# A change to a kernel

A Trainium2 kernel in Tile. Each change is traced through the code before it is run; then its result is given, and at the end why.

## The inputs

From the reference program:

~~~python
D_MODEL = 1024
BATCH = 1
SEQ = 256
DEPTH = 2
CHUNK = 64
QBLOCK = 64
N_EVEN = (DEPTH + 1) // 2
N_ODD = DEPTH // 2
A_HEADS = 8
A_HEAD_DIM = 64
A_WIDTH = A_HEADS * A_HEAD_DIM
IDX_HEADS = 16
IDX_DIM = 64
TOPK_MAX = 256
REL_BUCKETS = 32
REL_MAX_DIST = 128
B_GROUPS = 8
B_GROUP_DIM = 64
B_WIDTH = B_GROUPS * B_GROUP_DIM
B_CHUNK = 128
C_HEADS = 8
C_KEY_DIM = 128
C_VAL_DIM = 128
C_WIDTH = C_HEADS * C_VAL_DIM
D_FF = 2816
CONV_WIDTH = 3
EPS = 1e-6
AB_SPLITS = (A_WIDTH, A_WIDTH, A_WIDTH, IDX_HEADS * IDX_DIM, IDX_DIM, IDX_HEADS, B_WIDTH, B_WIDTH)
AB_IN = sum(AB_SPLITS)
C_SPLITS = (C_HEADS * C_KEY_DIM, C_HEADS * C_KEY_DIM, C_WIDTH, C_WIDTH)
C_IN = sum(C_SPLITS)
F32 = jnp.float32
DEPTH_2 = 1
DELTA_HEAD_DIM = 128
DELTA_WIDTH = D_MODEL // 2
N_DELTA_HEADS = DELTA_WIDTH // DELTA_HEAD_DIM
SHORT_CONV = 5
POOL_WINDOWS = (2, 4, 8, 16)
N_POOL_GROUPS = len(POOL_WINDOWS)
POOL_WIDTH = D_MODEL - DELTA_WIDTH
POOL_GROUP_DIM = POOL_WIDTH // N_POOL_GROUPS
def setup_inputs(seed=0):
    out = dict(first_inputs(seed))
    for name, value in second_inputs(seed + 1).items():
        if name != "x":
            out[name + "_2"] = value
    return out
def setup_inputs(seed=0):
    import zlib
    import numpy as np
    out = dict(_drawn_inputs(seed))
    spreads = {}
    factors = {'ab_b_s': 4.099,
     'norm_mix_w_2': 3.061,
     'head_norm_w_2': 6.738,
     'pool_scale_2': 3.982,
     'norm_ffn_w_2': 4.169,
     'norm_final_w_2': 2.833}
    for name, (base, spread) in spreads.items():
        noise = np.random.default_rng([zlib.crc32(name.encode()), seed]).standard_normal(out[name].shape)
        drawn = base * np.exp(spread * noise) if base else spread * noise
        out[name] = __import__('jax').numpy.asarray(drawn.astype(out[name].dtype))
    for name, factor in factors.items():
        out[name] = (out[name] * factor).astype(out[name].dtype)
    return out
~~~

## The kernel

This version passes the check below. Parts that the changes do not touch are left out, as marked.

~~~python
from contextlib import ExitStack
import numpy as np
import concourse.bass as bass
import concourse.tile as tile
from concourse import mybir
F32 = mybir.dt.float32
F32R = mybir.dt.float32r
U8 = mybir.dt.uint8
AF = mybir.ActivationFunctionType
OP = mybir.AluOpType
AX = mybir.AxisListType
PSUM = bass.MemoryType.PSUM
DRAM = bass.MemoryType.DRAM
D = 1024
S = 256
# ... lines 16 to 21 left out
CAP = 32
def constants():
# ... lines 24 to 49 left out
    rows = np.concatenate([np.concatenate(inv), (t % 64 != 0).astype(np.float32), np.arange(CAP) + 1.0]).astype(np.float32)[None, :]
    return {"c_base": base, "c_levels": levels, "c_onehot": onehot, "c_rows": rows}
class Kernel:
# ... lines 53 to 79 left out
    def gains(self):
        I = self.I
        rows = (I["mix_norm"][0:1, :], I["ffn_norm"][0:1, :], I["mix_norm"][1:2, :], I["ffn_norm"][1:2, :],
                I["final_norm"].rearrange("(a b) -> a b", a=1), I["norm_mix_w_2"], I["norm_ffn_w_2"],
                I["norm_final_w_2"].rearrange("(a b) -> a b", a=1))
        while len(self.gain_rows) < min(self.gain_at + 2, len(rows)):
            g = self.gain.tile([128, D], F32, name="gain")
            self.load(g, self.row_bc(rows[len(self.gain_rows)], D))
# ... lines 88 to 92 left out
    def plan(self):
        I, u = self.I, []
        def cols(w2, c0, n):
            for m0 in range(0, n, 2):
                m1 = min(2, n - m0)
                b = self.blk(w2, 0, 8, c0 + m0 * 128, m1 * 128)
                u.extend((b, 0, 8, m * 128, m * 128 + 128) for m in range(m1))
        def rows(w2, c0, order=(0, 2, 4, 6)):
            for k0 in order[::2]:
                b = self.blk(w2, k0, 4, c0, 512)
                u.extend((b, k, k + 2, 0, 512) for k in (0, 2))
        def ffn(l):
            wu, wd = I["ffn_w_up"][l], I["ffn_w_down"][l]
            pend = None
            for j0 in range(0, NJ, 2):
                va, vb = self.blk(wu, 0, 8, j0 * 128, 256), self.blk(wu, 0, 8, DFF + j0 * 128, 256)
                vd = self.blk(wd, j0, 2, 0, D)
                for jj in range(2):
                    u.extend((b, 0, 8, jj * 128, jj * 128 + 128) for b in (va, vb))
                    if pend:
                        u.append(pend)
                    pend = (vd, jj, jj + 1, 0, D)
            u.append(pend)
        w = I["ab_w_in"][0]
        cols(w, 2560, 1)
        for c in (1536, 2048, 0, 512):
            cols(w, c, 4)
        for c in (1024, 3152, 2640):
            rows(w, c)
        for c, k in ((0, 0), (1, 0), (0, 4), (1, 4)):
            rows(I["ab_w_out"][0], c * 512, (k, k + 2))
        ffn(0)
        w = I["c_w_in"][0]
        for c in (1024, 1536, 0, 512):
            cols(w, c, 4)
        for c in (2048, 2560, 3072, 3584):
            rows(w, c)
        for c, k in ((0, 0), (1, 0), (0, 4), (1, 4)):
            rows(I["c_w_out"][0], c * 512, (k, k + 2))
        ffn(1)
        w = I["w_in_2"][0]
        cols(w, 2048, 1)
        for c in (512, 2064, 1024, 0):
            cols(w, c, 4)
        rows(w, 1536)
        for c, k in ((0, 4), (1, 4), (0, 0), (1, 0)):
            rows(I["w_out_2"][0], c * 512, (k, k + 2))
        self.units, self.pos, self.ready = u, 0, []
    def prepare(self):
        b, k0, k1, c0, c1 = self.units[self.pos + len(self.ready)]
        nc = self.nc
        if "v" not in b:
            self.fetch(b)
        v = b["v"][:, k0:k1, c0:c1]
        h = self.spl.tile([128, 1024], F32R, name="wh")
        l = self.spl.tile([128, 1024], F32R, name="wl")
        hv = h.rearrange("p (k c) -> p k c", k=k1 - k0)
        lv = l.rearrange("p (k c) -> p k c", k=k1 - k0)
        nc.scalar.copy(hv, v)
        self.low.tensor_tensor(lv, v, hv.bitcast(F32), op=OP.subtract)
        self.ready.append((hv, lv))
# ... lines 154 to 169 left out
    def split_x(self, h, l, src):
        self.nc.scalar.copy(h, src)
        self.nc.vector.tensor_tensor(l, src, h.bitcast(F32), op=OP.subtract)
    def xT(self):
        return self.chunks(self.xtp, "xT", 8)
    @staticmethod
# ... lines 176 to 184 left out
    def formA(self, ps, x, k0, first, last):
        wh, wl = self.take(2, 512)
        xh, xl = x
        for u in range(2):
            k = k0 + u
            for t in range(2):
# ... lines 191 to 194 left out
                self.nc.tensor.matmul(ps[t], b, wh[:, u, :], start=False, stop=last and u == 1)
# ... lines 196 to 200 left out
    def formA_steps(self, x, done, order=(0, 2, 4, 6)):
        ps = []
        def step(i):
            if i == 0:
                ps.extend([self.acc(), self.acc()])
            self.formA(ps, x, order[i], i == 0, i == 3)
            if i == 3:
                done(ps)
        return [lambda i=i: step(i) for i in range(4)]
    def transposes(self, parts, ident=None):
        p = self.tp()
        for i, a in enumerate(parts):
            n, m = a.shape[0], a.shape[1]
            self.nc.tensor.transpose(p[:m, i * 128:i * 128 + n], a, (ident or self.ident)[:n, :n])
        return p
# ... lines 216 to 220 left out
    def norm(self, h, g, dst, junk=None):
        nc = self.nc
        r = []
        for t in range(2):
            ss = self.sm.tile([128, 1], F32, name="ss")
            nc.scalar.activation((junk or dst)[t], h[:, t, :], AF.Square, accum_out=ss)
            r.append(self.rstd(ss, 1.0 / D, 1))
# ... lines 228 to 232 left out
    def normT(self, h, g):
        xn = [self.spl.tile([128, D], F32, name="xn", bufs=2) for _ in range(2)]
        return self.turned(xn, self.norm(h, g, xn))
    def turned(self, xn, halves):
        xh, xl = self.xT()
        late = []
        def low():
            a, b, p = late.pop(0)
            self.nc.vector.tensor_tensor(b, p, a.bitcast(F32), op=OP.subtract)
        for t, q in halves:
            p = self.transposes([xn[t][:, (4 * q + j) * 128:(4 * q + j + 1) * 128] for j in range(4)])
# ... lines 244 to 254 left out
            hs = self.h[:, t, c * 512:(c + 1) * 512]
            self.nc.vector.tensor_tensor(hs, hs, ps[t], op=OP.add)
    def out_steps(self, y, segs):
        ps, seen, out = {}, {}, []
        def step(c, k0, i, last):
            if c not in ps:
                ps[c] = [self.acc(), self.acc()]
            self.formA(ps[c], y[k0], i, c not in seen, last)
            seen[c] = True
            if last:
                self.add_h(c, ps[c])
        for n, (c, k0) in enumerate(segs):
            final = all(a != c for a, _ in segs[n + 1:])
            for i in (0, 2):
# ... lines 269 to 282 stand in the diff
            f()
            for g, *a in side.get(i, ()):
                g(*a)
    def setup(self):
        nc, I, per = self.nc, self.I, self.per
        self.h = per.tile([128, 2, D], F32, name="h")
        for t in range(2):
            self.load(self.h[:, t, :], I["x"][0, t * 128:(t + 1) * 128, :])
        base = per.tile([128, 256], F32, name="base")
        self.load(base, I["c_base"][:, :256])
        self.ident, self.flip = base[:, :128], base[:, 128:]
        self.gain_rows, self.gain_at = [], 0
        self.mhalf = per.tile([128, 32], F32, name="mhalf")
        nc.gpsimd.memset(self.mhalf, -0.5)
    def params(self, pool):
        nc, I, per = self.nc, self.I, self.per
        stage = pool.tile([128, 16, 128], F32, name="yb")[:44]
        rows = lambda a: a.rearrange("(a b) -> a b", b=128)
        for l in range(2):
            self.param(stage[:, 4 * l:4 * l + 3, :], I["ffn_conv_w"][l].rearrange("i (a b) -> a i b", b=128))
            self.param(stage[:, 4 * l + 3, :], rows(I["ffn_conv_b"][l]))
        self.param(stage[:12, 8:13, :], I["conv_w_2"][0].rearrange("i (a b) -> a i b", b=128))
        self.param(stage[:4, 13, :], rows(I["pool_scale_2"][0]))
# ... lines 306 to 312 left out
        for i, n in enumerate(("fwd", "bwd")):
# ... lines 314 to 321 left out
        four = lambda p: p.rearrange("p (a c) -> p a c", a=4)
        def conv(l):
            p = self.transposes([stage[:, 4 * l + i, :] for i in range(4)])
            nc.scalar.copy(self.cw[l], four(p)[:, :, :44])
        def first():
            p = self.transposes([stage[:12, 8 + i, :] for i in range(4)])
            nc.vector.tensor_copy(self.cw2[:, 0:4, :], four(p)[:, :, :12])
# ... lines 329 to 349 left out
    def mixer_ab(self):
        nc, I, sm = self.nc, self.I, self.sm
        with ExitStack() as st:
            sp = st.enter_context(self.tc.tile_pool(name="s1", bufs=1))
            wk = st.enter_context(self.tc.tile_pool(name="s1w", bufs=2))
# ... lines 355 to 418 left out
            def pairs(dst, scale=1.0):
                hold = []
                def step(m):
                    if m % 2 == 0:
                        hold.append(self.mm())
                    p = hold[-1]
                    self.formB(p[:, (m % 2) * S:(m % 2 + 1) * S], x)
                    if m % 2 == 1:
                        nc.scalar.activation(dst[:, m - 1:m + 1, :], p.rearrange("p (a c) -> p a c", a=2), AF.Copy,
                                             scale=scale)
                return [lambda m=m: step(m) for m in range(dst.shape[1])]
            iqT = b8()
            side = [lambda: None, index_keys, lambda: None, index_keys_turned]
            side += [lambda i=i: bias_part(i) for i in range(4)] + [lambda i=i: spatial(i) for i in range(3)]
            self.weave(pairs(iqT), side)
# ... lines 434 to 436 left out
            def scores(t, h0, per):
# ... lines 438 to 445 left out
                for e in range(2):
                    rl = wk.tile([128, 512], F32, name="rl")
# ... lines 448 to 457 left out
            def select(t, rounds):
# ... lines 459 to 463 left out
                if rounds[-1] == 7:
                    nc.vector.tensor_scalar(score[t], score[t], GONE, NEG, op0=OP.not_equal, op1=OP.mult)
                    nc.gpsimd.tensor_tensor(bp[t], bias[:, :, S - W:], score[t][:, None, :].to_broadcast([128, 8, W]),
# ... lines 467 to 523 left out
            gv = self.spl.tile([128, D], F32, name="xn", bufs=2).rearrange("p (t c) -> p t c", t=2)
            gu = self.spl.tile([128, D], F32, name="xn", bufs=2).rearrange("p (t c) -> p t c", t=2)
            def gv_done(ps):
                rr = []
                for t in range(2):
                    nc.scalar.activation(gv[:, t, :], ps[t], AF.Gelu_apprx_tanh)
                    ss = sm.tile([128, 1], F32, name="ss")
                    sqj = wk.tile([128, 512], F32, name="rl")
# ... lines 532 to 562 left out
            main = pairs(qT, 0.125) + pairs(kT) + self.formA_steps(x, v_done)
            main += self.formA_steps(x, held.append) + self.formA_steps(x, held.append)
            self.along(main, {
# ... lines 566 to 574 left out
            out = self.out_steps({0: ya, 4: yb}, ((0, 0), (1, 0), (0, 4), (1, 4)))
            self.weave(out[:4], [lambda: None, lambda: mix(0), lambda: mix(1), gated])
# ... lines 577 to 580 left out
    def ffn(self, l):
        nc, I, sm = self.nc, self.I, self.sm
        wu, wd = I["ffn_w_up"][l], I["ffn_w_down"][l]
        with ExitStack() as st:
            wk = st.enter_context(self.tc.tile_pool(name=f"fw{l}", bufs=3))
# ... lines 586 to 595 left out
            def low(yy):
                gh = wk.tile([128, S], F32R, name="gh")
                gl = wk.tile([128, S], F32R, name="gl")
                self.split_x(gh, gl, yy[:, 0, :])
                return gh, gl
            def down(j, gg):
                wh, wl = [a[:, 0, :].rearrange("p (c n) -> p c n", c=2) for a in self.take(1, D)]
# ... lines 603 to 611 left out
            for j in range(NJ + 1):
# ... lines 613 to 617 left out
                if j < NJ:
                    yy = wk.tile([128, 2, S], F32, name="yy")
# ... lines 620 to 633 left out
    def mixer_c(self):
        nc, I, sm = self.nc, self.I, self.sm
        with ExitStack() as st:
            sp = st.enter_context(self.tc.tile_pool(name="s3", bufs=1))
            wk = st.enter_context(self.tc.tile_pool(name="s3w", bufs=2))
# ... lines 639 to 646 left out
            nc.vector.tensor_tensor(lb, lb, lm[:, None, :].to_broadcast([128, 2, 8]), op=OP.subtract)
# ... lines 648 to 650 left out
            nc.vector.tensor_tensor(lb, lb, lm[:, None, :].to_broadcast([128, 2, 8]), op=OP.mult)
            nc.vector.tensor_tensor(lm, lb[:, 0], lb[:, 1], op=OP.add)
            nc.vector.tensor_tensor(lb[:, 0], lm, lb[:, 0], op=OP.subtract)
            ca = sm.tile([128, 2, 8], F32, name="ca", bufs=1)
            nc.vector.tensor_scalar(ca[:, 0], lb[:, 0], -0.5, 0.5, op0=OP.mult, op1=OP.add)
            nc.vector.tensor_tensor(ca[:, 1], lb[:, 0], ca[:, 0], op=OP.add)
            x = self.normT(self.h, g)
            kk = sp.tile([128, 8, S], F32, name="kk")
            bb = sp.tile([128, 8, S], F32, name="bb")
            qq = sp.tile([128, 8, S], F32, name="qq")
            iv = sp.tile([128, 2, D], F32, name="iv")
            gt = sp.tile([128, 2, D], F32, name="gt")
            two = lambda p: p.rearrange("p (a c) -> p a c", a=2)
            def f_done(m, p):
                nc.scalar.activation(kk[:, m - 1:m + 1, :], two(p), AF.Tanh, scale=0.5)
                for mm in (m - 1, m):
# ... lines 667 to 673 stand in the diff
                hold = []
                def step(m):
                    if m % 2 == 0:
                        hold.append(self.mm())
                    p = hold[-1]
                    self.formB(p[:, (m % 2) * S:(m % 2 + 1) * S], x)
                    if m % 2 == 1:
                        done(m, p)
                return [lambda m=m: step(m) for m in range(8)]
            def i_done(c):
                def f(ps):
                    for t in range(2):
                        nc.scalar.copy(iv[:, t, c * 512:(c + 1) * 512], ps[t])
                return f
            def gate_done(c):
                def f(ps):
                    for t in range(2):
                        gts = gt[:, t, c * 512:(c + 1) * 512]
                        nc.scalar.activation(gts, ps[t], AF.Tanh, scale=0.5)
                        nc.vector.scalar_tensor_tensor(gts, gts, 1.0, ps[t], op0=OP.add, op1=OP.mult)
                return f
            four = lambda p: p.rearrange("p (a c) -> p a c", a=4)
            KQ = {}
            def heads(hp):
                hs = slice(2 * hp, 2 * hp + 2)
                return bb[:, hs, :], kk[:, hs, :], qq[:, hs, :]
            def scan(hp):
                for h in (2 * hp, 2 * hp + 1):
                    nc.vector.tensor_tensor_scan(bb[:, h, :], rst, bb[:, h, :], 0.0, OP.mult, OP.add)
            def level(hp, li):
                b2, k2, q2 = heads(hp)
# ... lines 705 to 721 stand in the diff
                    for t in range(2):
                        ts = slice(t * 128, (t + 1) * 128)
                        nc.tensor.matmul(four(p)[:, 2 * i + t, :], a[:, i, ts], b[:, i, ts], start=True, stop=True)
                nc.vector.copy_predicated(at[:, 2 * hp:2 * hp + 2].rearrange("p h t c -> p (h t) c"),
# ... lines 726 to 739 stand in the diff
                def factors():
                    nc.vector.tensor_tensor(KE, KE, k2, op=OP.mult)
                    nc.gpsimd.tensor_tensor(QE, QE, q2, op=OP.mult)
                def neighbours():
                    products(hp, KE, QE, 6)
# ... lines 745 to 751 stand in the diff
            def tiles(hp):
                KE, QE, eb = KQ[hp]
                p = self.tp()
# ... lines 755 to 778 stand in the diff
                p = self.tp()
                for t in range(2):
                    for i in range(2):
                        h = 2 * hp + i
                        hc = slice(h * 128, (h + 1) * 128)
                        oc = four(p)[:, 2 * t + i, :]
                        if t == 0:
                            nc.tensor.matmul(oc, at[:, h, 0, :], iv[:, 0, hc], start=True, stop=True)
                        else:
# ... lines 788 to 805 stand in the diff
                    self.split_x(ys[0][:, i], ys[1][:, i], pv[:, i])
            for f in pairs(f_done):
                f()
            nc.scalar.activation(bb, kk, AF.Ln)
            nc.vector.tensor_scalar(kk, kk, -1.0, 1.0, op0=OP.mult, op1=OP.add)
            qs = pairs(q_done)
# ... lines 812 to 829 stand in the diff
    def norm_norm(self):
        nc, sm = self.nc, self.sm
        g1, g2 = self.gains(), self.gains()
        xn = [self.spl.tile([128, D], F32, name="xn", bufs=2) for _ in range(2)]
        r = []
        for t in range(2):
            ht = self.h[:, t, :]
            s1, s2 = [sm.tile([128, 1], F32, name=n) for n in ("ss", "ss2")]
            nc.scalar.activation(xn[t], ht, AF.Square, accum_out=s1)
            nc.vector.tensor_tensor(ht, ht, g1, op=OP.mult)
            nc.scalar.activation(xn[t], ht, AF.Square, accum_out=s2)
            r1 = self.rstd(s1, 1.0 / D, 1)
            nc.gpsimd.tensor_tensor(s2, s2, r1, op=OP.mult)
            nc.gpsimd.tensor_tensor(s2, s2, r1, op=OP.mult)
            r2 = self.rstd(s2, 1.0 / D, 1, "rboth")
            nc.gpsimd.tensor_tensor(r2, r2, r1, op=OP.mult)
            r.append((r1, r2))
        def halves():
            for t in range(2):
                for q in range(2):
                    c = slice(q * 512, q * 512 + 512)
                    nc.vector.scalar_tensor_tensor(xn[t][:, c], self.h[:, t, c], r[t][1], g2[:, c], op0=OP.mult, op1=OP.mult)
                    yield t, q
        x = self.turned(xn, halves())
# ... lines 854 to 856 left out
    def mixer_d(self):
        nc, I, sm = self.nc, self.I, self.sm
        with ExitStack() as st:
            sp = st.enter_context(self.tc.tile_pool(name="s5", bufs=1))
            wk = st.enter_context(self.tc.tile_pool(name="s5w", bufs=2))
# ... lines 862 to 867 left out
            four = lambda a: a.rearrange("p (h c) -> p h c", h=4)
# ... lines 869 to 877 left out
            def qkv(first, dst):
                def silu(m):
                    d2 = dst[0][:, m:m + 2, :]
                    th = wk.tile([128, 2, S], F32, name="W1", bufs=3)
                    nc.scalar.activation(th, d2, AF.Tanh, scale=0.5)
                    nc.vector.scalar_tensor_tensor(d2, th, 1.0, d2, op0=OP.add, op1=OP.mult)
                def step(m):
                    if m == 0:
                        dst.append(sp.tile([128, 4, S], F32, name="kT" if first == 4 else "vT"))
                    if m < 4:
                        p = self.mm()
                        self.low = nc.gpsimd
                        self.formB(p[:, :S], x)
                        self.low = nc.vector
                    if m == 2 or m == 4:
                        silu(m - 2)
                    if m < 4:
                        conv(p[:, :S], first + m, dst[0][:, m, :])
                return [lambda m=m: step(m) for m in range(5)]
            def to_tokens(src, dst, t):
                p = self.transposes([src[:, h, t * 128:(t + 1) * 128] for h in range(4)])
                nc.scalar.copy(dst[:, t], four(p))
# ... lines 900 to 906 left out
            def rates(i):
# ... lines 908 to 911 left out
                elif i == 1:
# ... lines 913 to 915 left out
                    nc.vector.tensor_tensor(xa, ab[:, :, :, 0, :], dtb[:, None, :, :].to_broadcast([128, 2, 2, 4]), op=OP.add)
# ... lines 917 to 920 left out
                elif i == 2:
# ... lines 922 to 928 left out
                    nc.gpsimd.tensor_tensor(ax, ee, ax, op=OP.subtract)
                    nc.gpsimd.tensor_scalar(xa, xa, 0.0, None, op0=OP.max)
                elif i == 3:
# ... lines 932 to 936 left out
                    nc.gpsimd.tensor_tensor(gg, ln, nea[:, None, :, :].to_broadcast([128, 2, 2, 4]), op=OP.mult)
# ... lines 938 to 948 left out
            def keys(i):
                if i < 2:
                    to_tokens(kT[0], kt, i)
                    sq = wk.tile([128, 4, 128], F32, name="ov")
                    nc.scalar.activation(sq, kt[:, i], AF.Square)
                    nc.vector.tensor_reduce(ssk[:, 4 * i:4 * i + 4], sq, axis=AX.X, op=OP.add)
                elif i == 2:
                    rk = self.rstd(ssk, 0.25, 8)
                    nc.gpsimd.tensor_scalar(rk, rk, 0.5, None, op0=OP.mult)
                    for t, e in ((0, nc.vector), (1, nc.gpsimd)):
                        e.tensor_tensor(kt[:, t], kt[:, t], rk[:, 4 * t:4 * t + 4, None].to_broadcast([128, 4, 128]), op=OP.mult)
                else:
                    t = i - 3
                    p = self.transposes([kt[:, t, h, :] for h in range(4)])
                    nc.scalar.copy(kT[0][:, :, t * 128:(t + 1) * 128], four(p))
            eye4 = self.ident[:, None, :].to_broadcast([128, 4, 128])
            lvl = lambda i: self.levels[:, i:i + 1, :].to_broadcast([128, 4, 128])
            m4 = lambda a: a[:, None, :].to_broadcast([128, 4, 128])
# ... lines 967 to 969 left out
            for n, g in enumerate(groups):
                T[g] = t4(sp, f"T{n}")
                nc.gpsimd.tensor_copy(T[g], eye4)
            def decays(n):
                d, t = g = groups[n]
                p = self.transposes([G[:, d, t, h:h + 1].to_broadcast([128, 128]) for h in range(4)])
                Cn[g], DT[g] = t4(sp, f"Cn{n}"), t4(sp, f"DT{n}")
                nc.vector.tensor_tensor(DT[g], four(p), G[:, d, t, :, None].to_broadcast([128, 4, 128]), op=OP.subtract)
                nc.gpsimd.tensor_tensor(Cn[g], DT[g], m4(self.mask_cs[d]), op=OP.add)
                if d == t:
                    e = 127 if d == 0 else 0
                    nc.vector.tensor_tensor(kdc[:, d, :], four(p)[:, :, e], G[:, d, t, :], op=OP.subtract)
                    nc.scalar.activation(kdc[:, d, :], kdc[:, d, :], AF.Exp)
                else:
                    qdec[d] = t4(sp, f"qdec{d}")
                    nc.scalar.activation(qdec[d], four(p), AF.Exp)
# ... lines 986 to 991 left out
            def products(t):
                PK[t] = self.acc()
                for h in range(4):
                    kk = kT[0][:, h, t * 128:(t + 1) * 128]
                    nc.tensor.matmul(PK[t][:, h * 128:(h + 1) * 128], kk, kk, start=True, stop=True)
            def matrix(n):
                d, t = g = groups[n]
                U[g] = t4(sp, f"U{n}")
                for h in range(4):
                    nc.vector.scalar_tensor_tensor(Cn[g][:, h, :], four(PK[t])[:, h, :], nbet[:, t, d, h:h + 1],
                                                   Cn[g][:, h, :], op0=OP.mult, op1=OP.mult)
                nc.vector.copy_predicated(T[g], lvl(7 if d == 0 else 0), Cn[g])
            def turned(n):
                g = groups[n]
                p = self.transposes([T[g][:, h, :] for h in range(4)])
                nc.scalar.copy(U[g], four(p))
# ... lines 1008 to 1014 left out
            def level(n):
                li, g = 1 + n // 4, groups[n % 4]
                d, t = g
                def first():
                    W1[g] = wk.tile([128, 4, 128], F32, name="W1", bufs=3)
                    nc.scalar.copy(W1[g], four(product(Cn[g], U[g])))
                def second():
                    p = product(T[g], W1[g])
                    nc.vector.copy_predicated(U[g], lvl(li if d == 0 else 7 + li), four(p))
                def third():
                    if li < 6:
                        p = self.transposes([U[g][:, h, :] for h in range(4)])
                        nc.scalar.copy(T[g], four(p))
                        return
                    i = n % 4
                    vb[g], kd[g] = t4(sp, f"Cn{i}"), t4(sp, f"T{i}")
                    nc.vector.tensor_tensor(vb[g], vt[:, t], hbet[:, t, d, :, None].to_broadcast([128, 4, 128]), op=OP.mult)
# ... lines 1032 to 1047 stand in the diff
                    qs = self.spl.tile([128, D], F32, name="xn", bufs=2).rearrange("p (a b) -> p a b", a=4)
                    nc.gpsimd.tensor_tensor(qs, qT[0], qT[0], op=OP.mult)
                    qT.append(qs)
                elif i > 1:
                    t = i - 2
                    d = 1 - t
                    nc.gpsimd.tensor_tensor(qdec[d], qdec[d], qT[0][:, :, t * 128:(t + 1) * 128], op=OP.mult)
                    p = self.acc()
                    for h in range(4):
                        nc.tensor.matmul(p[:, h * 128:(h + 1) * 128], kT[0][:, h, t * 128:(t + 1) * 128],
                                         qT[0][:, h, t * 128:(t + 1) * 128], start=True, stop=True)
                    for d in range(2):
                        nc.vector.tensor_tensor(DT[d, t], DT[d, t], four(p), op=OP.mult)
                else:
# ... lines 1062 to 1072 left out
            def pool_load(gi):
                p = self.mm()
                self.formB(p[:, :S], x)
                buf = self.spl.tile([128, D], F32, name="xn", bufs=2)
# ... lines 1077 to 1080 left out
            def pool_sum(gi):
                buf = pool[gi]
                cur, first, step, i = buf[:, :280], 0, 1, 1
                while step < 2 << gi:
                    nxt = buf[:, i * 280:(i + 1) * 280]
                    first += step
                    nc.gpsimd.tensor_tensor(nxt[:, first:], cur[:, first:], cur[:, first - step:280 - step], op=OP.add)
                    cur, step, i = nxt, step * 2, 3 - i
                pool[gi] = buf[:, 16:272], cur[:, 15 + (1 << gi):]
            def pool_mean(gi):
                up, cur = pool[gi]
                pm = t4(wk, "De").rearrange("p h c -> p (h c)")[:, :S]
                nc.vector.scalar_tensor_tensor(pm, cur[:, :S], 1.0 / (2 << gi), up, op0=OP.mult, op1=OP.subtract)
                for e, c0 in enumerate((0, S - 8)):
                    pe = pm[:, c0:c0 + 8]
                    nc.gpsimd.tensor_tensor(pe, cur[:, c0:c0 + 8], inv[:, gi, e, :], op=OP.mult)
                    nc.gpsimd.tensor_tensor(pe, pe, up[:, c0:c0 + 8], op=OP.subtract)
# ... lines 1098 to 1103 left out
            def pool_low(gi):
                nc.vector.scalar_tensor_tensor(yP[1][:, gi, :], pool[gi], psc[:, gi:gi + 1], yP[0][:, gi, :].bitcast(F32),
                                               op0=OP.mult, op1=OP.subtract)
            vn, st1, wT, ov = {}, {}, {}, {}
            def into(p, a, b):
                for h in range(4):
                    nc.tensor.matmul(p[:, h * 128:(h + 1) * 128], a[:, h, :], b[:, h, :], start=True, stop=True)
                return four(p)
            def start(d):
                g, o = (d, d), (d, 1 - d)
                p = into(self.tp(), U[g], vb[g])
                vn[g] = t4(wk, "De")
                nc.scalar.copy(vn[g], p)
                p = into(self.mm(), kd[o], U[o])
                wT[d] = wk.tile([128, 4, 128], F32, name="W1", bufs=3)
                nc.vector.tensor_scalar(wT[d], p, -1.0, None, op0=OP.mult)
            def state(d):
                p = into(self.tp() if d else self.mm(), kd[d, d], vn[d, d])
                st1[d] = t4(wk, "st1")
                (nc.scalar.copy if d else nc.vector.tensor_copy)(st1[d], p)
            def fresh(d):
# ... lines 1125 to 1130 left out
                vn[o] = wk.tile([128, 4, 128], F32, name="W1", bufs=3)
                nc.scalar.copy(vn[o], four(p))
            def outputs(t):
                p = self.mm()
                d = 1 - t
                for h in range(4):
                    hc = slice(h * 128, (h + 1) * 128)
                    nc.tensor.matmul(p[:, hc], DT[0, t][:, h, :], vn[0, t][:, h, :], start=True, stop=False)
                    nc.tensor.matmul(p[:, hc], DT[1, t][:, h, :], vn[1, t][:, h, :], start=False, stop=False)
                    nc.tensor.matmul(p[:, hc], qdec[d][:, h, :], st1[d][:, h, :], start=False, stop=True)
                sso = sm.tile([128, 4], F32, name="sso4")
                ov[t] = wk.tile([128, 512], F32, name="ov")
                for h in range(4):
                    nc.scalar.activation(four(ov[t])[:, h, :], four(p)[:, h, :], AF.Square, scale=sc[:, 4 * t + h:4 * t + h + 1],
                                         accum_out=sso[:, h:h + 1])
                r = self.rstd(sso, 1.0 / 128, 4)
                nc.gpsimd.tensor_scalar(r, r, 0.5, None, op0=OP.mult)
                nc.gpsimd.tensor_tensor(r, r, sc[:, 4 * t:4 * t + 4], op=OP.mult)
                for h in range(4):
                    nc.vector.scalar_tensor_tensor(ov[t][:, h * 128:(h + 1) * 128], four(p)[:, h, :], r[:, h:h + 1], ghd,
                                                   op0=OP.mult, op1=OP.mult)
                nc.vector.tensor_tensor(ov[t], ov[t], gz[0][:, t, :], op=OP.mult)
            y = []
            def outputs_turned(t):
                if t == 0:
                    y.extend(a[:, :4] for a in self.xT())
                p = self.transposes([ov[t][:, h * 128:(h + 1) * 128] for h in range(4)])
                cs = slice(t * 128, (t + 1) * 128)
                self.split_x(y[0][:, :, cs], y[1][:, :, cs], four(p))
# ... lines 1160 to 1167 left out
            self.weave(qkv(4, kT), [call(rates, i) for i in (1, 2, 3)])
            vs, qs = qkv(8, vT), qkv(0, qT)
            column = lambda n: vs[n]()
            for step in (((pool_load, 0), (keys, 0), (keys, 1), (rates, 4)),
                         ((pool_sum, 0), (pool_load, 1), (keys, 2), (decays, 0)),
                         ((pool_mean, 0), (exps, 0), (pool_load, 2), (keys, 3), (keys, 4), (pool_sum, 1), (decays, 1)),
                         ((pool_mean, 1), (exps, 1), (products, 0), (pool_out, 0), (pool_load, 3), (decays, 2), (pool_sum, 2)),
                         ((pool_low, 0), (exps, 2), (pool_mean, 2), (matrix, 0), (pool_out, 1), (column, 0), (decays, 3),
                          (pool_sum, 3)),
                         ((pool_low, 1), (exps, 3), (pool_mean, 3), (matrix, 1), (products, 1), (pool_out, 2), (turned, 0),
                          (column, 1)),
                         ((pool_low, 2), (matrix, 2), (pool_out, 3), (turned, 1), (column, 2)),
                         ((pool_low, 3), (matrix, 3), (turned, 2), (column, 3)),
# ... lines 1181 to 1187 stand in the diff
                if n < 4:
                    dense.append(call(late_decays, n))
            self.weave(lv[:24], dense + [call(queries, i) for i in (2, 3, 0, 1)])
            for f in lv[24:]:
                f()
            out = self.out_steps({0: y, 4: yP}, ((0, 4), (1, 4), (0, 0), (1, 0)))
            tail = [lambda: start(0), lambda: start(1), lambda: (state(0), state(1)), lambda: (fresh(0), fresh(1)),
                    lambda: outputs(0), lambda: outputs(1), lambda: outputs_turned(0), lambda: outputs_turned(1)]
            self.weave(self.formA_steps(x, z_done) + out[:4], tail)
            for f in out[4:]:
                f()
        self.dump("h6", self.h.rearrange("p a b -> p (a b)"))
    def moe(self):
        nc, I, sm = self.nc, self.I, self.sm
# ... lines 1202 to 1224 left out
        with ExitStack() as st:
            sp = st.enter_context(self.tc.tile_pool(name="s6", bufs=1))
            wk = st.enter_context(self.tc.tile_pool(name="s6w", bufs=2))
# ... lines 1228 to 1230 left out
            parts = sp.tile([128, 2, 2, D], F32R, name="sct")
# ... lines 1232 to 1237 left out
            tmp = st2.enter_context(self.tc.tile_pool(name="s6t", bufs=1))
            rw, iot = self.rw, self.crow[:, None, 64 + S:]
            xn = tmp.tile([128, 2, D], F32, name="xn2")
            xnT = sp.tile([128, 2, 8, S], F32, name="xgT")[:, 0]
            for t, q in self.norm(self.h, g, [xn[:, t, :] for t in range(2)]):
                p = self.transposes([xn[:, t, (4 * q + j) * 128:(4 * q + j + 1) * 128] for j in range(4)])
                nc.scalar.copy(xnT[:, 4 * q:4 * q + 4, t * 128:(t + 1) * 128], p.rearrange("p (j c) -> p j c", j=4))
            for t in range(2):
# ... lines 1246 to 1249 left out
                nc.vector.tensor_reduce(nmx, p[:, :NE], axis=AX.X, op=OP.max, negate=True)
# ... lines 1251 to 1254 left out
            for t in range(2):
                nc.scalar.copy(parts[:, 0, t, :], xn[:, t, :])
                nc.gpsimd.tensor_tensor(parts[:, 1, t, :], xn[:, t, :], parts[:, 0, t, :].bitcast(F32), op=OP.subtract)
# ... lines 1258 to 1274 left out
            for t in range(2):
                nc.vector.tensor_tensor(oh[:, t], iot.to_broadcast([128, NE, CAP]),
                                        slot[:, t, :, None].to_broadcast([128, NE, CAP]), op=OP.is_equal)
# ... lines 1278 to 1290 left out
            def scatter_rows(t, e0):
                rp = wk.tile([128, 4, 4, CAP], F32, name="rp")
                src = oh[:, t, e0:e0 + 4, :].bitcast(F32)
                for e in range(4):
                    nc.vector.tensor_scalar(rp[:, e], src[:, e:e + 1, :].to_broadcast([128, 4, CAP]),
# ... lines 1296 to 1299 left out
            def expert(e):
                x = lambda k: xgT[:, k, e * CAP:(e + 1) * CAP]
                pg = []
                hg = wk.tile([128, 512], F32, name="hg")
# ... lines 1304 to 1326 left out
                hT = wk.tile([128, 4, 128], F32, name="hT")
# ... lines 1328 to 1332 left out
                def back(c):
                    yv = wk.tile([128, 512], F32, name="yv")
# ... lines 1335 to 1360 left out
    def run(self):
# ... lines 1362 to 1366 left out
        with ExitStack() as st:
            self.spl = st.enter_context(self.tc.tile_pool(name="spl", bufs=4))
# ... lines 1369 to 1393 left out
def kernel(**inputs):
# ... lines 1395 to 1400 left out
    for n, a in named.items():
        arrays[f"in_{n}_dram"] = a
        aps[n] = nc.dram_tensor(f"in_{n}_dram", a.shape, mybir.dt.from_np(a.dtype), kind="ExternalInput").ap()
    out = nc.dram_tensor("out_0_dram", (1, S, D), F32, kind="ExternalOutput").ap()
# ... lines 1405 to 1409 left out
~~~

## The check

Each version is built for the chip and then run in the instruction-level simulator with its race detector on. The run must end, and the outputs must be finite and agree with the reference within bounds. A version can fail by a data race, a semaphore race, a deadlock, NaN or inf, wrong values, a read of memory that it has not written, or a refusal by the build. The simulator fills memory that was never written with NaN and refuses most reads of bytes that still belong to an earlier tile. Tile gives a tile its slot at its first write; tiles of one tag take their slots in the order in which the code first writes them, while other ready work may be reordered; a deadlock over slots is found when the kernel is built.

## Change 1, to the kernel above

~~~diff
--- before.py
+++ after.py
@@ -269,14 +269,25 @@
                 out.append(lambda c=c, k0=k0, i=i, last=final and i == 2: step(c, k0, i, last))
         return out
     @staticmethod
-    def weave(main, side, lead=0):
+    def weave(main, side, rest=0):
         n, m, done = len(main), len(side), 0
         for i, f in enumerate(main):
             f()
-            want = m * max(0, i + 1 - lead) // (n - lead)
+            want = min(m, m * (i + 1) // (n - rest))
             while done < want:
                 side[done]()
                 done += 1
+    @staticmethod
+    def pipeline(items, delays, order=None):
+        made = {}
+        def step(s):
+            for i in order or range(len(delays)):
+                n = s - delays[i]
+                if 0 <= n < len(items):
+                    if i == 0:
+                        made[n] = items[n]()
+                    made[n][i]()
+        return [lambda s=s: step(s) for s in range(len(items) + max(delays))]
     @staticmethod
     def along(main, side):
         for i, f in enumerate(main):
@@ -667,7 +678,7 @@
                     nc.vector.tensor_scalar(kk[:, mm, :], kk[:, mm, :], ca[:, 0, mm:mm + 1], ca[:, 1, mm:mm + 1],
                                             op0=OP.mult, op1=OP.add)
             def q_done(m, p):
-                th = wk.tile([128, 512], F32, name="X", bufs=5)
+                th = wk.tile([128, 512], F32, name="X", bufs=6)
                 nc.scalar.activation(th, p, AF.Tanh, scale=0.5)
                 nc.vector.scalar_tensor_tensor(qq[:, m - 1:m + 1, :], two(th), 1.0, two(p), op0=OP.add, op1=OP.mult)
             def pairs(done):
@@ -705,17 +716,18 @@
                 B = 2 << li
                 hf = B // 2
                 cut = lambda a: a.rearrange("p h (n b) -> p (h n) b", b=B)
-                x2 = wk.tile([128, 512], F32, name="X", bufs=5)
+                x2 = wk.tile([128, 512], F32, name="X", bufs=6)
                 Xv, bv = cut(two(x2)), cut(b2)
-                def decay():
+                def differences():
                     ref = bv[:, :, hf - 1:hf].to_broadcast([128, 512 // B, hf])
                     nc.vector.tensor_tensor(Xv[:, :, :hf], ref, bv[:, :, :hf], op=OP.subtract)
                     nc.gpsimd.tensor_tensor(Xv[:, :, hf:], bv[:, :, hf:], ref, op=OP.subtract)
+                def decay():
                     nc.scalar.activation(x2, x2, AF.Exp)
                 def factors():
                     nc.vector.tensor_tensor(Xv[:, :, :hf], Xv[:, :, :hf], cut(k2)[:, :, :hf], op=OP.mult)
                     nc.gpsimd.tensor_tensor(Xv[:, :, hf:], Xv[:, :, hf:], cut(q2)[:, :, hf:], op=OP.mult)
-                return decay, factors, lambda: products(hp, two(x2), two(x2), li)
+                return differences, decay, factors, lambda: products(hp, two(x2), two(x2), li)
             def products(hp, a, b, mask):
                 p = self.tp()
                 for i in range(2):
@@ -726,14 +738,15 @@
                                           self.levels[:, mask:mask + 1, :].to_broadcast([128, 4, 128]), four(p))
             def chunk_ends(hp):
                 b2, k2, q2 = heads(hp)
-                KE = two(wk.tile([128, 512], F32, name="X", bufs=5))
-                QE = two(wk.tile([128, 512], F32, name="X", bufs=5))
+                KE = two(wk.tile([128, 512], F32, name="X", bufs=6))
+                QE = two(wk.tile([128, 512], F32, name="X", bufs=6))
                 eb = sm.tile([128, 8, 1], F32, name="eb")
                 KQ[hp] = KE, QE, eb
+                c64 = lambda a: a.rearrange("p h (n b) -> p (h n) b", b=64)
+                last = c64(b2)[:, :, 63:64]
+                def differences():
+                    nc.vector.tensor_tensor(c64(KE), last.to_broadcast([128, 8, 64]), c64(b2), op=OP.subtract)
                 def decay():
-                    c64 = lambda a: a.rearrange("p h (n b) -> p (h n) b", b=64)
-                    last = c64(b2)[:, :, 63:64]
-                    nc.vector.tensor_tensor(c64(KE), last.to_broadcast([128, 8, 64]), c64(b2), op=OP.subtract)
                     nc.scalar.activation(KE, KE, AF.Exp)
                     nc.scalar.activation(QE, b2, AF.Exp)
                     nc.scalar.activation(eb, last, AF.Exp)
@@ -745,7 +758,7 @@
                     for i in range(2):
                         nc.vector.tensor_scalar(KE[:, i, 0:64], KE[:, i, 0:64], eb[:, 4 * i + 1, :], None, op0=OP.mult)
                         nc.vector.tensor_scalar(QE[:, i, 192:256], QE[:, i, 192:256], eb[:, 4 * i + 2, :], None, op0=OP.mult)
-                return decay, factors, neighbours
+                return differences, decay, factors, neighbours
             def diagonal(hp):
                 b2, k2, q2 = heads(hp)
                 products(hp, k2, q2, 14)
@@ -755,24 +768,6 @@
                 for i in range(2):
                     nc.tensor.matmul(p[:, i * 128:(i + 1) * 128], KE[:, i, :128], QE[:, i, 128:], start=True, stop=True)
                 nc.scalar.copy(ax[:, 2 * hp:2 * hp + 2, :], two(p[:, :256]))
-            def decay_steps():
-                items = []
-                none = lambda: None
-                for hp in range(4):
-                    items += [lambda hp=hp, li=li: level(hp, li) for li in range(6)]
-                    items += [lambda hp=hp: chunk_ends(hp),
-                              lambda hp=hp: (lambda: hp < 3 and scan(hp + 1), none, lambda: diagonal(hp)),
-                              lambda hp=hp: (none, none, lambda: tiles(hp))]
-                made = {}
-                def step(n):
-                    if n < len(items):
-                        made[n] = items[n]()
-                        made[n][0]()
-                    if 0 <= n - 1 < len(items):
-                        made[n - 1][1]()
-                    if 0 <= n - 2 < len(items):
-                        made[n - 2][2]()
-                return [lambda n=n: step(n) for n in range(len(items) + 2)]
             y = self.chunks(sp, "yT", 8)
             O = {}
             def outputs(hp):
@@ -788,18 +783,20 @@
                             nc.tensor.matmul(oc, ax[:, h, :], iv[:, 0, hc], start=True, stop=False)
                             nc.tensor.matmul(oc, at[:, h, 1, :], iv[:, 1, hc], start=False, stop=True)
                 sso = sm.tile([128, 4], F32, name="sso4")
-                ov = wk.tile([128, 512], F32, name="X", bufs=5)
+                ov = self.spl.tile([128, D], F32, name="xn", bufs=2)[:, :512]
                 for j in range(4):
                     nc.scalar.activation(four(ov)[:, j, :], four(p)[:, j, :], AF.Square, accum_out=sso[:, j:j + 1])
                 r = self.rstd(sso, 0.25 / 128, 4)
                 nc.gpsimd.tensor_scalar(r, r, 0.25, None, op0=OP.mult)
+                O[hp] = p, r, ov
+            def outputs_scaled(hp):
+                p, r, ov = O[hp]
                 for j in range(4):
                     nc.vector.scalar_tensor_tensor(four(ov)[:, j, :], four(p)[:, j, :], r[:, j:j + 1], gco, op0=OP.mult,
                                                    op1=OP.mult)
-                nc.vector.tensor_tensor(two(ov), two(ov), gt[:, :, hp * 256:(hp + 1) * 256], op=OP.mult)
-                O[hp] = ov
+                nc.gpsimd.tensor_tensor(two(ov), two(ov), gt[:, :, hp * 256:(hp + 1) * 256], op=OP.mult)
             def outputs_turned(hp):
-                p = self.transposes([four(O[hp])[:, j, :] for j in range(4)])
+                p = self.transposes([four(O[hp][2])[:, j, :] for j in range(4)])
                 pv = p.rearrange("p (t i c) -> p i t c", t=2, i=2)
                 ys = [a[:, 2 * hp:2 * hp + 2, :].rearrange("p i (t c) -> p i t c", t=2) for a in y]
                 for i in range(2):
@@ -812,18 +809,26 @@
             qs[0]()
             qs[1]()
             dense = qs[2:]
-            for done in (i_done(0), i_done(1), gate_done(0)):
+            for done in (i_done(0), i_done(1), gate_done(0), gate_done(1)):
                 dense += self.formA_steps(x, done)
+            out = self.out_steps({0: [a[:, :4] for a in y], 4: [a[:, 4:] for a in y]}, ((0, 0), (1, 0), (0, 4), (1, 4)))
             scan(0)
-            steps = decay_steps()
-            self.weave(dense, steps[:29])
-            self.weave(self.formA_steps(x, gate_done(1)),
-                       steps[29:31] + [lambda: outputs(0)] + steps[31:33] + [lambda: outputs_turned(0), lambda: outputs(1)]
-                       + steps[33:35] + [lambda: outputs_turned(1)])
-            out = self.out_steps({0: [a[:, :4] for a in y], 4: [a[:, 4:] for a in y]}, ((0, 0), (1, 0), (0, 4), (1, 4)))
-            self.weave(out[:4], steps[35:37] + [lambda: outputs(2)] + steps[37:] + [lambda: outputs(3),
-                                                                                   lambda: outputs_turned(2)])
-            outputs_turned(3)
+            none = lambda: None
+            def after(item, f, hp):
+                return lambda: (lambda a: a[:3] + (lambda: [a[3](), f(hp)],))(item())
+            items = []
+            for hp in range(4):
+                new = [lambda hp=hp, li=li: level(hp, li) for li in range(6)]
+                new += [lambda hp=hp: chunk_ends(hp),
+                        lambda hp=hp: (none, none, lambda: hp < 3 and scan(hp + 1), lambda: diagonal(hp)),
+                        lambda hp=hp: (none, none, none, lambda: tiles(hp))]
+                if hp:
+                    for i, f in enumerate((outputs, outputs_scaled, outputs_turned)):
+                        new[2 * i + 1] = after(new[2 * i + 1], f, hp - 1)
+                items += new
+            steps = self.pipeline(items, (0, 1, 2, 3), (1, 2, 0, 3))
+            steps += [lambda f=f: f(3) for f in (outputs, outputs_scaled, outputs_turned)]
+            self.weave(dense + out[:4], steps)
             for f in out[4:]:
                 f()
         self.dump("h3", self.h.rearrange("p a b -> p (a b)"))
@@ -1032,16 +1037,6 @@
                     by = kdc[:, d, :, None] if d == t else eg[:, d, t, :, None]
                     nc.gpsimd.tensor_tensor(kd[g], kt[:, t], by.to_broadcast([128, 4, 128]), op=OP.mult)
                 return first, second, third
-            def pipeline(items, delays, order=None):
-                made = {}
-                def step(s):
-                    for i in order or range(len(delays)):
-                        n = s - delays[i]
-                        if 0 <= n < len(items):
-                            if i == 0:
-                                made[n] = items[n]()
-                            made[n][i]()
-                return [lambda s=s: step(s) for s in range(len(items) + max(delays))]
             sc = sm.tile([128, 8], F32, name="sc8", bufs=1)
             def queries(i):
                 if i == 0:
@@ -1181,7 +1176,7 @@
                          ((column, 4), (turned, 3))):
                 for f, n in step:
                     f(n)
-            lv = pipeline([lambda n=n: level(n) for n in range(24)], (0, 1, 3))
+            lv = self.pipeline([lambda n=n: level(n) for n in range(24)], (0, 1, 3))
             dense = [lambda: [to_tokens(vT[0], vt, t) for t in range(2)]]
             for n in range(5):
                 dense.append(qs[n])
~~~

### Trace

1. The hunks in order.
- `weave`: `lead` becomes `rest`; `want = min(m, m * (i + 1) // (n - rest))`. `pipeline` moves to a static method, text unchanged.
- `q_done`: `th`, tag "X", goes from `bufs=5` to `bufs=6`.
- `level`: `x2` gets bufs 6; `decay` splits into `differences` and `decay`; four stages are returned.
- `chunk_ends`: `KE`, `QE` get bufs 6; the same split; `c64` and `last` are hoisted.
- `decay_steps` is removed.
- `outputs`: `ov` moves from tag "X" to `self.spl` tag "xn" (bufs 2), columns 0:512; the scaling moves to `outputs_scaled`; the `gt` multiply moves from VectorE to GpSimd; `O[hp] = p, r, ov` keeps the PSUM tile across steps.
- The schedule: `gate_done(1)` joins `dense`; 36 items run with delays (0,1,2,3), order (1,2,0,3); the outputs of `hp - 1` hang on items of `hp`; one `weave(dense + out[:4], steps)`.
- `mixer_d`: the local `pipeline` gives way to `self.pipeline`, same arguments.

2. `weave` with `rest=0`. The old formula with `lead=0` is `m * (i + 1) // n`, which never exceeds m, so the `min` changes nothing. Every printed call passes two arguments. `pipeline` in `mixer_d` runs the same code as before.

3. Counts. `dense` is `qs[2:]` (6) plus 4×4 formA steps, 22 in all; `out[:4]` brings n to 26. Items are 4×9 = 36, pipeline steps 36+3 = 39, plus 3 tail steps, m = 42. After main index i, `want = 42*(i+1)//26`: i=0 gives 1, 1 gives 3, 3 gives 6, 5 gives 9, 9 gives 16, 13 gives 22, 17 gives 29, 21 gives 35, 22 gives 37, 23 gives 38, 24 gives 40, 25 gives 42. Step s is traced after the first i with want above s. All 42 steps are traced.

4. Item n = 9hp + j runs stage k at step n+k. `made[n]` is set at stage 0 in step n, before stage 1 in step n+1, so the order (1,2,0,3) finds every entry. `after` binds `item`, `f`, `hp` as arguments. `outputs(hp-1)` runs at step 9hp+4, `outputs_scaled` at 9hp+6, `outputs_turned` at 9hp+8: (13,15,17), (22,24,26), (31,33,35), and (39,40,41) for head pair 3.

5. Is `bb` scanned before it is read? `scan(hp+1)` is stage 2 of item 9hp+7, step 9hp+9. `differences` of level (hp+1, 0) is stage 0 of item 9hp+9, the same step. The order (1,2,0,3) traces stage 2 ahead of stage 0, so the scan comes first. `scan(0)` stands before the weave; `hp < 3` stops a fifth scan.

6. Is `qq` written before it is read? Pair 1 is written at i=1 (`qs[3]`), pair 2 at i=3, pair 3 at i=5. First `factors` of pair hp is step 9hp+2: step 11 is traced after i=7, later than all three writes. Pair 0 comes from `qs[1]()` before the weave.

7. `iv`, `at`, `ax`, `gt`. `i_done(0)` fires at i=9, `i_done(1)` at 13, `gate_done(0)` at 17, `gate_done(1)` at 21. `outputs(0)` is step 13. want reaches 14 at i=8: 42×9//26 = 378//26 = 14. So step 13 is traced after i=8, one main step before `i_done(0)`. It contains `nc.tensor.matmul(oc, at[:, h, 0, :], iv[:, 0, hc], start=True, stop=True)` with h = 0, 1. The only printed writer is `nc.scalar.copy(iv[:, t, c * 512:(c + 1) * 512], ps[t])`, run by `done(ps)` under `if i == 3`. The first formA group occupies main indices 6, 7, 8, 9, so the copy is traced at i=9.

8. Recheck of step 7. Values of want: i=6 gives 294//26 = 11, i=7 gives 336//26 = 12, i=8 gives 14. After i=8, steps 12 and 13 are traced. Item 10 is `new[1]` of hp=1, wrapped with `outputs`, hp−1 = 0; its stage 3 runs at s = 10+3 = 13. `iv` is a fresh tile, `sp.tile([128, 2, D], F32, name="iv")`, and no access to it precedes this matmul in the trace. Dependencies follow trace order, so the read of `iv[:, 0, 0:128]` has no producer to wait for; the later copy is ordered behind it. The matmul reads bytes that `iv` has not written. In the passing version `outputs(0)` came in the second weave, after both `i_done` calls.

9. The same question for `gt`. `outputs_scaled(0)` is step 15; want at i=9 is 16, so it is traced after i=9. It reads `gt[:, :, 0:256]`, and `gate_done(0)` writes `gt[:, t, 0:512]` only at i=17. A second read before any write. `outputs_scaled(1)`, step 24, is traced at i=15 (42×16//26 = 25), again before i=17. `outputs_scaled(2)`, step 33, falls at i=21 (i=20 gives 33, i=21 gives 35), just behind `gate_done(1)`, and is in order. `outputs(1)` at step 22 (i=14) and `outputs(2)` at step 31 find `iv` written.

10. `at` and `ax`. `tiles(0)` is stage 3 of item 8, step 11, ahead of `outputs(0)` at 13; `tiles(3)` is step 38, ahead of 39. `out[0]` and `out[1]`, at i=22 and 23, read `y[:, :4]`, written at steps 17 and 26, both traced by i=16.

11. Tag "X", six slots. A level tile is first written at step n and released after step n+3. At step 6 items 3, 4, 5 and `KE` are live; `QE` is first written at step 7; both last to `tiles` at step 11. At step 11: `KE`, `QE`, items 9, 10, 11 make five, and `th` in steps up to 8 adds one at most. Six suffice. Growth is one slot of 2 KiB per partition; the total cannot be formed from the printed lines.

12. Tag "xn", two slots. The `normT` tiles are finished once `turned` has read them. Each `ov` lives from `outputs` to `outputs_turned`, four steps, nine steps apart, so one is live at a time.

13. PSUM from `self.tp()`. `p` of `outputs(0)` is held from step 13 to 15; `products` at steps 14 and 15 takes further tiles meanwhile, each released by its own `copy_predicated`. The slot count of `tp` is in lines left out. The GpSimd multiply takes `ov` and `gt`, both in SBUF, which respects the bar on GpSimd operands stated in the Trainium skill, "PSUM — Partial Sum Buffer".

14. Weighing. The read of `iv` at step 13 is fixed by trace order and occurs on every schedule; the reads of `gt` at steps 15 and 24 follow it. Tile gives a slot at the first write, so a read of a tile with no earlier write may be refused at build time; how the builder treats it is not printed, and the Trainium skill does not say. On the printed lines the fault is a read of memory the tile has not written, in a region earlier pools may have used. The forecast is a failure at the first matmul of `outputs(0)`, as a read of unwritten or foreign bytes.

Verdict before the run: it reads memory that it has not written, or goes out of bounds (chance of passing: 3 in 100).

### Result

The version read memory that it had not written, or went out of bounds.

~~~text
RuntimeError: Attempt to read data for sbuf tensor iv_3650 (id: 464) accessed memory that's potentially conflicting with
  - tik_223 (line 396, 
~~~

## Trying a fix

Steps 7 and 8 found it: iv_3650 (id 464) is `iv`, read by `outputs(0)` before `i_done(0)`; `tik_223`, whose cut line carries 396, is the earlier tensor. The `gt` reads of `outputs_scaled(0)` and `(1)` share the slip. A repair must trace outputs after both writers, yet before `out[0]`.

~~~diff
--- before.py
+++ after.py
@@ -823,8 +823,8 @@
                         lambda hp=hp: (none, none, lambda: hp < 3 and scan(hp + 1), lambda: diagonal(hp)),
                         lambda hp=hp: (none, none, none, lambda: tiles(hp))]
-                if hp:
-                    for i, f in enumerate((outputs, outputs_scaled, outputs_turned)):
-                        new[2 * i + 1] = after(new[2 * i + 1], f, hp - 1)
                 items += new
+            for hp, n in enumerate((22, 27, 31)):
+                for i, f in enumerate((outputs, outputs_scaled, outputs_turned)):
+                    items[n + 2 * i] = after(items[n + 2 * i], f, hp)
             steps = self.pipeline(items, (0, 1, 2, 3), (1, 2, 0, 3))
             steps += [lambda f=f: f(3) for f in (outputs, outputs_scaled, outputs_turned)]
~~~

The triples now stand at steps (25, 27, 29), (30, 32, 34), (34, 36, 38). Step 27 follows `gate_done(0)` at i=17, step 36 follows `gate_done(1)` at i=21, and `outputs_turned(1)` is traced at i=21, before `out[0]`. Each PSUM tile is still held across two `products` calls, and only one `ov` is live at a time. The left-out slot count of `tp` and a numeric or race fault hidden by the first remain the risks; both look modest. Chance of passing: 86 in 100.

The patched version passed the check.

The run bears out the cure: every `iv` and `gt` read now follows its writer. For pairs 0 and 1 the patch gives up the placement beside the next head pair; pair 2 stays beside pair 3, three steps later. A chip run was not made. "A repair must trace outputs after both writers, yet before `out[0]`" is too strict: of `iv` and `gt`, `outputs(0)` reads only `iv`, and only pair 0 feeds `out[0]`. "Across two `products` calls" fails for pair 3, which has none.

## Why change 1 failed

For most reads, the bytes that a read takes from a tile must be written earlier in trace order than that read. Before the change, two weaves in sequence protected `iv`: `outputs(0)` came after both `i_done` calls. The same rule covers `gt`. A chip would be harmed too (not run): nothing makes the matmul wait for the copy, and the Trainium skill, "Trainium Architecture — The Big Picture", says engines synchronize only through semaphores.

The trace in hindsight. Steps 7 and 8 decided it, and step 9 holds for `gt`. Step 12 miscounts the last head pair: its `ov` starts at step 39, eight steps after step 31, and ends at step 41; the conclusion that one `ov` is live at a time holds.

The result settles the doubt in step 14: the build accepted the read, and the simulator refused it. The second fault, the `gt` reads at steps 15 and 24, was not named by the message; in the patched version the `gt` reads fall at steps 27, 32, 36 and 40, each behind its `gate_done`.

Step 13 rested on left-out lines for the slots of `tp`; the patched version, which holds `p` over the same number of `products` calls, passed. "The later copy is ordered behind it" in step 8 was a guess about the builder that no run shows.

To carry over. When a change merges weaves or moves consumers into a pipelined step list, compute the main index at which each moved read is traced and compare it with the indices of the callbacks that write the bytes it reads. In this `weave` an equal index is safe, because the main step is traced before the side steps.
